# A change to a kernel

A Trainium2 kernel in raw Bass for eight cores. Each change is traced through the code before it is run; then its result is given, and at the end why.

## The inputs

From the reference program:

~~~python
D_MODEL = 1024
BATCH = 8
SEQ = 2048
DEPTH = 1
RET_HEADS = 4
RET_DK = 64
RET_DV = 128
RET_CHUNK = 128
RET_ROPE_BASE = 10000.0
SWA_HEADS = 8
SWA_KV_HEADS = 2
SWA_HEAD_DIM = 64
SWA_GROUP = SWA_HEADS // SWA_KV_HEADS
WINDOW = 128
SWA_BLOCK = WINDOW
NUM_BUCKETS = 32
MAX_DISTANCE = 128
RET_QK = RET_HEADS * RET_DK
RET_V = RET_HEADS * RET_DV
SWA_Q = SWA_HEADS * SWA_HEAD_DIM
SWA_KV = SWA_KV_HEADS * SWA_HEAD_DIM
D_MIX = RET_V + SWA_Q
SPLIT_SIZES = (RET_QK, RET_QK, RET_V, RET_V, SWA_Q, SWA_KV, SWA_KV, SWA_Q)
D_IN = sum(SPLIT_SIZES)
NORM_EPS = 1e-6
GN_EPS = 1e-5
NEG_INF = -1e30
def setup_inputs(seed: int = 0) -> dict:
    key = jax.random.key(seed)
    ks = jax.random.split(key, 9)
    f32 = jnp.float32
    x = jax.random.normal(ks[0], (BATCH, SEQ, D_MODEL), f32)
    norm_w = 1.0 + 0.02 * jax.random.normal(ks[1], (D_MODEL,), f32)
    w_in = jax.random.normal(ks[2], (D_MODEL, D_IN), f32) * D_MODEL ** -0.5
    ret_norm_w = 1.0 + 0.02 * jax.random.normal(ks[3], (RET_V,), f32)
    q_norm_w = 1.0 + 0.02 * jax.random.normal(ks[4], (SWA_HEAD_DIM,), f32)
    k_norm_w = 1.0 + 0.02 * jax.random.normal(ks[5], (SWA_HEAD_DIM,), f32)
    sinks = 0.5 * jax.random.normal(ks[6], (SWA_HEADS,), f32)
    rel_bias = 0.1 * jax.random.normal(ks[7], (NUM_BUCKETS, SWA_HEADS), f32)
    w_out = jax.random.normal(ks[8], (D_MIX, D_MODEL), f32) * D_MIX ** -0.5
    return {"x": x, "norm_w": norm_w, "w_in": w_in, "ret_norm_w": ret_norm_w,
            "q_norm_w": q_norm_w, "k_norm_w": k_norm_w, "sinks": sinks,
            "rel_bias": rel_bias, "w_out": w_out}
~~~

## The kernel

This version passes the check below. Parts that the changes do not touch are left out, as marked.

~~~python
import math
from contextlib import ExitStack
import numpy as np
import concourse.bass as bass
import concourse.mybir as mybir
from concourse.bass_utils import run_bass_kernel_spmd
F32 = mybir.dt.float32
BF16 = mybir.dt.bfloat16
AF = mybir.ActivationFunctionType
ALU = mybir.AluOpType
AX = mybir.AxisListType
D_MODEL = 1024
SEQ = 2048
NT = SEQ // 128
D_IN = 2816
N_CORES = 8
NORM_EPS = 1e-6
GN_EPS = 1e-5
C_QK, C_V, C_RG, C_SQ, C_SKV, C_SG = 0, 512, 1024, 1536, 2048, 2304
LEAD = 4
# ... lines 21 to 42 stand in the diff
    nf = np.maximum(n, 1).astype(np.float32)
    large = max_exact + (np.log(nf / np.float32(max_exact)) / np.float32(math.log(128 / max_exact))
                         * np.float32(32 - max_exact)).astype(np.int32)
    large = np.minimum(large, 31)
    return np.where(n < max_exact, n, large)
def _consts():
    c = {}
    c["ident"] = np.eye(128, dtype=np.float32)
    jj = np.arange(128)[:, None]
    ii = np.arange(128)[None, :]
    c["maskc"] = (ii >= jj).astype(np.float32)
    bk = _t5_bucket_np((127 - np.arange(256)) % 128)
    oh = np.zeros((32, 256), np.float32)
    oh[bk, np.arange(256)] = 1.0
    c["oh"] = np.tile(oh, (3, 1))
    half = 32
    inv_freq = 10000.0 ** (-np.arange(half, dtype=np.float64) / half)
    pos = np.arange(SEQ, dtype=np.float64)
    ang = pos[:, None] * inv_freq[None, :]
    h = np.arange(4, dtype=np.float64)
    gamma = 1.0 - np.exp2(-5.0 - h)
    s = np.concatenate([gamma[None, :] ** (pos[:, None] - SEQ // 2),
                        gamma[None, :] ** (SEQ // 2 - pos[:, None]) * (64.0 ** -0.5)], axis=1)
    rope = np.stack([np.cos(ang)[:, None, :] * s[:, :, None], np.sin(ang)[:, None, :] * s[:, :, None]], axis=1)
    c["rope"] = rope.reshape(SEQ, 512).astype(np.float32)
# ... lines 68 to 70 left out
def build_nc():
    nc = bass.Bass("TRN2", target_bir_lowering=False)
    def din(name, shape):
        return nc.dram_tensor(name, list(shape), F32, kind="ExternalInput").ap()
    x_d = din("x", [SEQ, D_MODEL])
    win_d = din("w_in", [D_MODEL, D_IN])
    wout_d = din("w_out", [D_MODEL, D_MODEL])
# ... lines 78 to 83 stand in the diff
            return es.enter_context(nc.sbuf_tensor("s_" + name, list(shape), dt))
        def sem(name):
            return es.enter_context(nc.semaphore(name))
        def sems(text):
            return [sem(name) for name in text.split()]
        w_in_bf = sb("w_in_bf", [128, 8, D_IN], BF16)
        w_out_bf = sb("w_out_bf", [128, 8, D_MODEL], BF16)
        par = sb("par", [128, P_N])
# ... lines 92 to 94 left out
        mtmp = sb("mtmp", [128, 8])
        eps6 = sb("eps6", [128, 1])
        eps5 = sb("eps5", [128, 1])
        oh_bf = sb("oh_bf", [96, 256], BF16)
        rb3 = sb("rb3", [96, 8], BF16)
# ... lines 100 to 106 stand in the diff
        ss = [sb(f"ss{i}", [128, 4]) for i in range(2)]
        xn = [sb(f"xn{i}", [128, D_MODEL], BF16) for i in range(2)]
        xT = [sb(f"xT{i}", [128, 8, 128], BF16) for i in range(NXT)]
        t1 = sb("t1", [128, 512])
        t2 = sb("t2", [128, 512])
        qkr = [sb(f"qkr{i}", [128, 512], BF16) for i in range(5)]
        qkT = [sb(f"qkT{i}", [128, 4, 128], BF16) for i in range(5)]
        vb = [sb(f"vb{i}", [128, 512], BF16) for i in range(5)]
        gates = sb("gates", [128, 1024])
# ... lines 116 to 124 left out
        ys = sb("ys", [128, 1024])
        mixed = sb("mixed", [128, D_MODEL], BF16)
        Pff = sb("Pff", [128, 1024])
        Pbf = [sb(f"Pbf{i}", [128, 512], BF16) for i in range(4)]
        den = [sb(f"den{i}", [128, 16]) for i in range(2)]
        mT = [sb(f"mT{i}", [128, 8, 128], BF16) for i in range(2)]
        gate_r, gate_s = gates[:, 0:512], gates[:, 512:1024]
        ybuf, gs2 = ys[:, 0:512], ys[:, 512:1024]
        Pf = [Pff[:, 0:512], Pff[:, 512:1024]]
        bank = [es.enter_context(nc.psum_tensor(f"p_b{i}", [128, 512], F32)) for i in range(8)]
# ... lines 135 to 141 stand in the diff
        P_QK = [bank[0], bank[1], bank[2], bank[7]]
        P_V = [bank[5], bank[6], bank[0], bank[1]]
        P_SQ = [bank[2], bank[5], bank[6], bank[7]]
        P_SKV = [bank[0], bank[1], bank[4], bank[3]]
        B_E = [bank[5], bank[6]]
# ... lines 147 to 152 left out
            return P_V[f] if f < LEAD else B_V
        def b_sq(f):
            return P_SQ[f] if f < LEAD else B_SQ
        def b_skv(f):
            return P_SKV[f] if f < LEAD else B_SKV
# ... lines 158 to 169 stand in the diff
        (a_sum, a_ln, a_rs, a_vb, a_sqq, a_sqk, a_vx, a_lnq, a_rq, a_qkT, a_gr, a_gs, a_qnT, a_p, a_lng, a_gn,
         a_e, a_es) = sems(
# ... lines 172 to 182 stand in the diff
            return tile[:, :].rearrange("p (h f d) -> p h f d", h=8, f=2)
        def wait_xT(engine, t):
            if t <= LEAD:
                engine.wait_ge(v_xT, 2 * t + 2)
            else:
                engine.wait_ge(d_xT[t % 2], 16 * ((t - LEAD - 1) // 2 + 1))
        def wait_qkT(engine, t):
            if t < LEAD:
                engine.wait_ge(a_qkT, t + 1)
            else:
                engine.wait_ge(d_qkT[t % 2], 16 * ((t - LEAD) // 2 + 1))
        def wait_qnT(engine, t):
            if t < LEAD:
# ... lines 196 to 218 stand in the diff
            def load_rot(t):
# ... lines 220 to 246 stand in the diff
            def turn_qn(f):
                sp.wait_ge(v_qn, f + 1)
                sp.wait_ge(v_kn, 2 * f + 2)
                if f > LEAD + 1:
                    sp.wait_ge(p_s, n_scores(f - LEAD))
                sp.dma_start_transpose(out=qknT[f % 6][:, :, :], in_=qkn[f % 2][:, :]).then_inc(d_qnT[f % 2], 16)
            def turn_ret(t):
                sp.wait_ge(g_mr, t + 1)
                if t > 1:
                    sp.wait_ge(p_o, 2 * t - 2)
                sp.dma_start_transpose(out=mT[t % 2][:, 0:4, :], in_=mixed[:, 0:512]).then_inc(d_mTr, 16)
            def turn_swa(t):
                sp.wait_ge(v_ms, 2 * t + 2)
                if t > 1:
                    sp.wait_ge(p_o, 2 * t - 2)
                sp.dma_start_transpose(out=mT[t % 2][:, 4:8, :], in_=mixed[:, 512:1024]).then_inc(d_mTs, 16)
# ... lines 263 to 290 stand in the diff
                    turn_swa(t - 1)
                if t + 7 < NT:
                    load_x(t + 7)
                if t + 6 < NT:
# ... lines 295 to 309 stand in the diff
            store(NT - 1, 0)
            store(NT - 1, 1)
            for i in range(2 * NXR):
# ... lines 313 to 319 stand in the diff
                    pe.wait_ge(v_kn, 2)
                    pe.wait_ge(a_vx, 1)
                for c in range(8):
                    ins = pe.transpose(T_X[t][:, c * 128:(c + 1) * 128], xn[t % 2][:, c * 128:(c + 1) * 128], ident[:, :])
                ins.then_inc(p_x, 1)
            def project(t, out, c0, n, done):
# ... lines 326 to 338 stand in the diff
            def proj_qk(f):
                if f > LEAD:
                    pe.wait_ge(v_qn, f)
                project(f, b_qk(f), C_QK, 512, p_qk)
            def proj_v(f):
                if f < 2:
                    pe.wait_ge(a_e, 2)
                if f == 2 or f == 3:
                    pe.wait_ge(v_rot, f - 1)
# ... lines 348 to 353 left out
                project(f, b_v(f), C_V, 512, p_v)
            def proj_sq(f):
                if f == 0:
                    pe.wait_ge(v_rot, 3)
                if f == 1 or f == 2:
                    pe.wait_ge(a_vb, f)
                if f == 3:
                    pe.wait_ge(v_rot, 4)
                if f >= LEAD:
                    pe.wait_ge(v_rot, f + 1)
                project(f, b_sq(f), C_SQ, 512, p_sq)
            def proj_skv(f):
# ... lines 366 to 373 left out
                project(f, b_skv(f), C_SKV, 256, p_skv)
            def proj_rg(t):
# ... lines 376 to 379 left out
                project(t, B_RG, C_RG, 512, p_rg)
            def proj_sg(t):
                if t == 0:
                    pe.wait_ge(v_kn, 2 * LEAD)
                    pe.wait_ge(a_vx, LEAD)
                if t > 0:
# ... lines 386 to 392 stand in the diff
                    pe.wait_ge(a_qkT, f - 1)
                for p in range(4):
                    ins = pe.transpose(T_QK[f][:, p * 128:(p + 1) * 128], qkr[f % 5][:, p * 128:(p + 1) * 128], ident[:, :])
                ins.then_inc(p_tqk, 1)
            def transpose_qn(f):
# ... lines 398 to 407 left out
            def scores_cur(t):
# ... lines 409 to 415 left out
                if t > 1:
                    pe.wait_ge(v_ot, 2 * t - 2)
                for g in range(2):
                    score(t, 0, g, B_SC[g])
            def scores_prev(t):
                pe.wait_ge(v_ms, 2 * t)
# ... lines 422 to 432 left out
            def ret_state(t):
# ... lines 434 to 438 left out
                for p in range(2):
                    ins = pe.matmul(B_KV[:, p * 256:(p + 1) * 256], qkr[t % 5][:, 256 + p * 128:256 + (p + 1) * 128],
# ... lines 441 to 455 left out
            def attend(t):
                pe.wait_ge(g_p, n_scores(t + 1))
                if t + 1 < NT:
                    pe.wait_ge(v_T, 2 * t + 2)
                for g in range(2):
                    if g == 1 and t == 0:
                        pe.wait_ge(a_qnT, LEAD)
                    if g == 1 and t > 0:
                        pe.wait_ge(v_ot, 2 * t - 1)
# ... lines 465 to 472 left out
            def out_proj(t, hf):
                if hf == 0 and t + 1 < NT:
                    pe.wait_ge(a_p, n_scores(t + 2))
                if hf == 0 and t + 1 == NT:
                    pe.wait_ge(v_ms, 2 * NT)
                if hf == 1 and t + 1 < NT:
                    pe.wait_ge(v_sT, 2 * t + 4)
# ... lines 480 to 491 stand in the diff
                        pe.wait_ge(d_mTs, 16 * (t + 1))
                    ins = pe.matmul(B_O[hf][:, :], mT[t % 2][:, c, :], w_out_bf[:, c, hf * 512:(hf + 1) * 512],
                                    start=c == 0, stop=c == 7)
                ins.then_inc(p_o, 1)
            pe.wait_ge(v_oh, 1)
            pe.wait_ge(v_rb, 2)
            for i in range(128):
                ins = pe.matmul(B_E[i // 64][:, (i % 64) * 8:(i % 64 + 1) * 8], oh_bf[:, 127 - i:255 - i], rb3[:, :],
                                start=True, stop=True)
                if i % 64 == 63:
                    ins.then_inc(p_e, 1)
# ... lines 503 to 513 stand in the diff
                transpose_qk(f)
            for f in range(LEAD):
                proj_sq(f)
            for f in range(LEAD):
                proj_skv(f)
# ... lines 519 to 550 left out
        def act_program(act):
            def norm_stat(t):
                act.wait_ge(dx[t % NXS], 16 * (t // NXS + 1))
                if 1 < t < LEAD + 3:
                    act.wait_ge(p_x, t - 1)
                if t >= LEAD + 3:
                    wait_xT(act, t - 2)
                act.activation(xn[t % 2][:, :], xs[t % NXS][:, :], AF.Square,
                               accum_out=ss[t % 2][:, 0:1]).then_inc(a_sum, 1)
                act.wait_ge(a_sum, t + 1)
                if t == 0:
                    act.wait_ge(v_set, 2)
                act.activation(ss[t % 2][:, 1:2], ss[t % 2][:, 0:1], AF.Ln, bias=eps6[:, 0:1],
                               scale=1.0 / D_MODEL).then_inc(a_ln, 1)
                act.wait_ge(a_ln, t + 1)
                act.activation(ss[t % 2][:, 2:3], ss[t % 2][:, 1:2], AF.Exp, scale=-0.5).then_inc(a_rs, 1)
            def bias_exp(half):
                act.wait_ge(p_e, half + 1)
                act.wait_ge(v_mt, 7)
                act.activation(EBp[:, :, half * 64:(half + 1) * 64].rearrange("p h i -> p i h"),
                               B_E[half][:, :].rearrange("p (i h) -> p i h", h=8), AF.Exp,
                               bias=mtmp[:, 5:6], scale=1.0).then_inc(a_e, 1)
# ... lines 573 to 587 left out
            def copy_sv(f):
                if f == 0:
                    act.wait_ge(g_set, 8)
# ... lines 591 to 594 left out
            def qk_norm(f):
                act.wait_ge(v_redq, f + 1)
                act.wait_ge(v_redk, f + 1)
                act.activation(ssq[f % 5][:, 10:20], ssq[f % 5][:, 0:10], AF.Ln, bias=eps6[:, 0:1],
                               scale=1.0 / 64).then_inc(a_lnq, 1)
# ... lines 600 to 602 left out
                act.activation(ssq[f % 5][:, 20:30], ssq[f % 5][:, 10:20], AF.Exp, scale=-0.5).then_inc(a_rq, 1)
# ... lines 604 to 611 left out
            def gate_ret(t):
                act.wait_ge(p_rg, t + 1)
                if t > 0:
                    act.wait_ge(g_mr, t)
                act.activation(gate_r, B_RG[:, :], AF.Silu).then_inc(a_gr, 1)
            def gate_swa(t):
                act.wait_ge(p_sg, t + 1)
                if t > 0:
                    act.wait_ge(g_gs, 2 * t)
                act.activation(gate_s, B_SG[:, :], AF.Silu).then_inc(a_gs, 1)
            def exps(t, which):
                for g in range(2):
                    n = n_scores(t) + 2 * which + g
                    act.wait_ge(p_s, n + 1)
                    if n > 1:
                        act.wait_ge(g_p, n - 1)
                    act.activation(Pf[n % 2], (B_SP if which else B_SC)[g][:, :], AF.Exp, bias=mtmp[:, 6:7],
                                   scale=1.0).then_inc(a_p, 1)
            def gn_norm(t):
                act.wait_ge(v_ag, t + 1)
                b = bmv[t % 2]
                act.activation(b[:, 8:12], b[:, 0:8].rearrange("p (h s) -> p h s", s=2)[:, :, 1], AF.Ln,
                               bias=eps5[:, 0:1], scale=1.0).then_inc(a_lng, 1)
# ... lines 635 to 637 left out
                act.activation(b[:, 12:16], b[:, 8:12], AF.Exp, scale=-0.5).then_inc(a_gn, 1)
            norm_stat(0)
            norm_stat(1)
            act.wait_ge(v_mt, 7)
            act.activation(esink[:, :], par[:, P_SK:P_SK + 8], AF.Exp, bias=mtmp[:, 4:5], scale=1.0).then_inc(a_es, 1)
            bias_exp(0)
            bias_exp(1)
            norm_stat(2)
            norm_stat(3)
# ... lines 647 to 655 stand in the diff
                qk_norm(f)
                if f + 1 < LEAD:
                    square_k(f + 1)
# ... lines 659 to 666 stand in the diff
                if f < NT:
# ... lines 668 to 675 stand in the diff
                    copy_sv(f)
                gn_norm(t)
                if f < NT:
                    qk_norm(f)
# ... lines 680 to 691 stand in the diff
                    dve.tensor_copy(xT[t][:, hf * 4:(hf + 1) * 4, :],
                                    T_X[t][:, hf * 512:(hf + 1) * 512].rearrange("p (c t) -> p c t", c=4)).then_inc(v_xT, 1)
            def rotate(f):
# ... lines 695 to 703 stand in the diff
                    dve.wait_ge(a_lnq, f - 4)
                dve.tensor_reduce(ssq[f % 5][:, 8:10], sqj[:, 512:640].rearrange("p (h d) -> p h d", h=2), AX.X,
                                  ALU.add).then_inc(v_redk, 1)
            def sum_q(f):
                dve.wait_ge(a_sqq, f + 1)
                if f > 4:
                    dve.wait_ge(a_lnq, f - 4)
                dve.tensor_reduce(ssq[f % 5][:, 0:8], sqj[:, 0:512].rearrange("p (h d) -> p h d", h=8), AX.X,
                                  ALU.add).then_inc(v_redq, 1)
            def scale_qk(f):
# ... lines 714 to 719 left out
                dve.tensor_tensor(qkn[f % 2][:, 0:512].rearrange("p (h g d) -> p h g d", h=4, g=2),
                                  b_sq(f)[:, :].rearrange("p (g h d) -> p h g d", g=2, h=4), rrq, ALU.mult).then_inc(v_qn, 1)
                if f == 0:
                    dve.wait_ge(v_kwq, 2)
                for g in range(2):
                    dve.scalar_tensor_tensor(qkn[f % 2][:, 512 + g * 64:512 + (g + 1) * 64], b_skv(f)[:, g * 64:(g + 1) * 64],
                                             ssq[f % 5][:, 28 + g:29 + g], kwq_bc[:, g * 64:(g + 1) * 64],
                                             ALU.mult, ALU.mult).then_inc(v_kn, 1)
            def mask_ret(t):
# ... lines 729 to 732 left out
                for hh in range(2):
                    dve.tensor_tensor(view[:, :, hh, :], B_PS[hh][:, 0:256].rearrange("p (a i) -> p a i", a=2),
                                      par[:, P_MC:P_MC + 128].unsqueeze(1).to_broadcast([128, 2, 128]),
                                      ALU.mult).then_inc(v_sT, 1)
            def update_state(t):
# ... lines 738 to 740 left out
                for hh in range(2):
# ... lines 742 to 745 left out
                    else:
                        dve.tensor_tensor(Tst[lo:lo + 64, :, :], Tst[lo:lo + 64, :, :], kv, ALU.add).then_inc(v_T, 1)
            def state_bf(t):
                if t == 0:
                    dve.wait_ge(g_set, 8)
# ... lines 751 to 767 left out
            def normalize(t):
                dve.wait_ge(a_gn, t + 1)
                if t > 0:
                    dve.wait_ge(g_mr, t)
                for h in range(4):
                    ins = dve.tensor_scalar(ybuf[:, h * 128:(h + 1) * 128], B_PR[:, h * 128:(h + 1) * 128],
                                            bmv[t % 2][:, 2 * h:2 * h + 1], bmv[t % 2][:, 12 + h:13 + h],
                                            ALU.subtract, ALU.mult)
                ins.then_inc(v_y, 1)
            def denominators(t, g):
# ... lines 778 to 781 left out
                if t > 1:
                    dve.wait_ge(g_gs, 2 * t - 2)
                dve.tensor_tensor(den[t % 2][:, g * 4:(g + 1) * 4], out[:, :, 64], esink[:, g * 4:(g + 1) * 4],
                                  ALU.add).then_inc(v_den, 1)
                dve.wait_ge(v_den, 2 * t + g + 1)
                dve.reciprocal(den[t % 2][:, 8 + g * 4:8 + (g + 1) * 4],
                               den[t % 2][:, g * 4:(g + 1) * 4]).then_inc(v_rec, 1)
            def mix_swa(t, g):
                dve.wait_ge(g_gs, 2 * t + g + 1)
# ... lines 791 to 793 left out
                dve.tensor_tensor(mixed[:, 512 + g * 256:512 + (g + 1) * 256].rearrange("p (h d) -> p h d", h=4),
                                  out[:, :, 0:64], gs2[:, g * 256:(g + 1) * 256].rearrange("p (h d) -> p h d", h=4),
                                  ALU.mult).then_inc(v_ms, 1)
            def residual(t, hf):
                dve.wait_ge(p_o, 2 * t + hf + 1)
                dve.wait_ge(dxr[t % NXR], 16 * (t // NXR + 1))
                dve.tensor_tensor(xr[t % NXR][:, hf * 512:(hf + 1) * 512], B_O[hf][:, :],
                                  xr[t % NXR][:, hf * 512:(hf + 1) * 512], ALU.add).then_inc(v_ot, 1)
            dve.memset(eps6[:, :], NORM_EPS).then_inc(v_set, 1)
            dve.memset(eps5[:, :], GN_EPS).then_inc(v_set, 1)
            dve.wait_ge(d_ohb, 16)
            dve.tensor_copy(oh_bf[:, :], t1[0:96, 0:256]).then_inc(v_oh, 1)
            rb, res = t1[0:96, 256:264], t1[0:96, 272:280]
            dve.tensor_copy(rb3[:, :], rb).then_inc(v_rbm, 1)
            dve.wait_ge(v_rbm, 1)
            dve.tensor_tensor(res, rb, rb3[:, :], ALU.subtract).then_inc(v_rbm, 1)
# ... lines 810 to 812 left out
            dve.tensor_tensor(res, res, rbm[:, :], ALU.subtract).then_inc(v_rbm, 1)
            dve.tensor_copy(rb3[32:64, :], rbm[32:64, :]).then_inc(v_rb, 1)
            dve.wait_ge(v_rbm, 4)
            dve.tensor_copy(rb3[64:96, :], t1[64:96, 272:280]).then_inc(v_rb, 1)
            dve.wait_ge(d_par, 16)
            dve.tensor_copy(ident[:, :], par[:, P_ID:P_ID + 128]).then_inc(v_ident, 1)
            qkw = t2[:, 0:64]
            dve.tensor_tensor(qkw, par[:, P_QW:P_QW + 64], par[:, P_KW:P_KW + 64], ALU.mult).then_inc(v_qkw, 1)
            dve.wait_ge(v_qkw, 1)
            dve.tensor_reduce(mtmp[:, 0:1], qkw, AX.X, ALU.max, apply_absolute_value=True).then_inc(v_mt, 1)
            dve.tensor_reduce(mtmp[:, 1:2], par[:, P_SK:P_SK + 8], AX.X, ALU.max).then_inc(v_mt, 1)
            dve.tensor_reduce(mtmp[:, 2:3], par[:, P_RB:P_RB + 256], AX.X, ALU.max).then_inc(v_mt, 1)
            for g in range(2):
                dve.tensor_scalar(kwq_bc[:, g * 64:(g + 1) * 64], qkw, 0.125, None, ALU.mult,
                                  ALU.bypass).then_inc(v_kwq, 1)
            dve.wait_ge(v_mt, 3)
            dve.tensor_scalar(mtmp[:, 5:6], mtmp[:, 2:3], -1.0, None, ALU.mult, ALU.bypass)
            dve.scalar_tensor_tensor(mtmp[:, 3:4], mtmp[:, 0:1], 8.0, mtmp[:, 2:3], ALU.mult, ALU.add).then_inc(v_mt, 1)
            dve.wait_ge(v_mt, 4)
            dve.scalar_tensor_tensor(mtmp[:, 4:5], mtmp[:, 3:4], mtmp[:, 1:2], mtmp[:, 1:2], ALU.max,
                                     ALU.max).then_inc(v_mt, 1)
            dve.wait_ge(v_mt, 5)
# ... lines 835 to 871 stand in the diff
            scale_qk(0)
# ... lines 873 to 897 stand in the diff
                if t + 1 < NT:
                    state_bf(t)
                if f < NT:
                    sum_q(f)
                    sum_k(f)
                normalize(t)
                if t > 0:
                    residual(t - 1, 0)
# ... lines 906 to 913 stand in the diff
                denominators(t, 1)
# ... lines 915 to 935 stand in the diff
                    pool.wait_ge(p_kv, f - LEAD)
                a, b, o = halves(t1), halves(t2), halves(qkr[f % 5])
                pool.tensor_tensor(o[:, :, 0, :], a[:, :, 0, :], b[:, :, 1, :], ALU.subtract).then_inc(g_qkr, 1)
                pool.tensor_tensor(o[:, :, 1, :], a[:, :, 1, :], b[:, :, 0, :], ALU.add).then_inc(g_qkr, 1)
            def weigh_scores(t, which):
                EB = EBp if which else EBc
                if t == 0:
                    pool.wait_ge(v_ebc, 1)
                if t == 1 and which:
                    pool.wait_ge(v_ebp, 1)
                if t > 0:
                    pool.wait_ge(p_pv, 2 * t)
                for g in range(2):
                    n = n_scores(t) + 2 * which + g
                    pool.wait_ge(a_p, n + 1)
                    pool.tensor_tensor(Pbf[2 * g + which][:, :], Pf[n % 2],
                                       EB[:, g * 4:(g + 1) * 4, :].rearrange("p h i -> p (h i)"),
                                       ALU.mult).then_inc(g_p, 1)
            def mix_ret(t):
# ... lines 955 to 958 left out
                pool.tensor_tensor(mixed[:, 0:512], ybuf, gate_r, ALU.mult).then_inc(g_mr, 1)
            def gate_den(t, g):
                pool.wait_ge(v_rec, 2 * t + g + 1)
                pool.wait_ge(a_gs, t + 1)
                if t > 0:
                    pool.wait_ge(v_ms, 2 * t)
                pool.tensor_tensor(gs2[:, g * 256:(g + 1) * 256].rearrange("p (h d) -> p h d", h=4),
                                   gate_s[:, g * 256:(g + 1) * 256].rearrange("p (h d) -> p h d", h=4),
                                   den[t % 2][:, 8 + g * 4:8 + (g + 1) * 4].unsqueeze(2).to_broadcast([128, 4, 64]),
                                   ALU.mult).then_inc(g_gs, 1)
            for i in range(2):
# ... lines 970 to 1024 stand in the diff
            block.vector(dve_program)
            block.gpsimd(pool_program)
            block.sync(sp_program)
    return nc
_CONSTS = None
def kernel(x, norm_w, w_in, ret_norm_w, q_norm_w, k_norm_w, sinks, rel_bias, w_out):
    global _CONSTS
    if _CONSTS is None:
        _CONSTS = _consts()
    f = lambda a: np.ascontiguousarray(np.asarray(a, dtype=np.float32))
# ... lines 1035 to 1044 stand in the diff
    in_maps = [dict(shared, x=np.ascontiguousarray(x[i])) for i in range(N_CORES)]
    res = run_bass_kernel_spmd(nc, in_maps, core_ids=list(range(N_CORES)))
    return np.stack([np.asarray(r["out"], dtype=np.float32).reshape(SEQ, D_MODEL) for r in res.results], axis=0)
~~~

## The check

Each version is built for the chip and then run in the instruction-level simulator with its race detector on. The run must end, and the outputs must be finite and agree with the reference within bounds. A version can fail by a data race, a semaphore race, a deadlock, NaN or inf, wrong values, a read of memory that it has not written, or a refusal by the build. The simulator fills memory that was never written with NaN and refuses most reads of bytes that still belong to an earlier tile. The race detector takes semaphore waits and drains, with what follows from them, as order. Queue order serves between TensorE's matmuls and transposes, except in the row-tile case below; on another engine it does not order a compute instruction's write after an earlier compute instruction's read, whatever the distance. It also counts as data races, when nothing orders them, two engines on one PSUM bank and 32-partition quadrant, reads included; two matmuls from different row tiles of one tiling mode into one bank and quadrant; and two Pool instructions in which different Q7 cores both read or both write the same 16 partitions, the cores being counted from each operand's start partition. A wait on an engine's compute instruction covers its earlier compute instructions. Most reads of SBUF or PSUM bytes last written under another tensor's name are refused, padding included.

## Change 1, to the kernel above

~~~diff
--- before.py
+++ after.py
@@ -21,22 +21,9 @@
 NXS = 4
 NXR = 3
 NXT = 7
-P_NW, P_RW, P_QW, P_KW, P_SK, P_RB, P_ID, P_MC, P_N = 0, 8, 16, 80, 144, 152, 408, 536, 664
-W_FRONT = [(0, c0, 512, c, 2) for c0 in (C_QK, C_V, C_SQ) for c in (0, 2, 4, 6)]
-W_FRONT += [(0, C_SKV, 256, c, 4) for c in (0, 4)]
-W_GATES = [(0, c0, 512, c, 2) for c0 in (C_RG, C_SG) for c in (0, 2, 4, 6)]
-W_OUT = [(1, c0, 512, c, 2) for c0 in (0, 512) for c in (0, 2, 4, 6)]
-PIECES = W_FRONT + W_GATES + W_OUT
-N_FRONT = len(W_FRONT)
-LATE_SLOTS = (0, 1, 2, 3, 5, 6)
-def piece_slot(n):
-    return n % 10 if n < N_FRONT else LATE_SLOTS[(n - N_FRONT) % 6]
-def slot_turn(n):
-    return sum(piece_slot(m) == piece_slot(n) for m in range(n + 1))
-def casts_done(n):
-    return sum(p[4] // 2 for p in PIECES[:n + 1])
-def pieces_of(matrix, c0):
-    return [n for n, p in enumerate(PIECES) if p[0] == matrix and p[1] == c0]
+P_RW, P_QW, P_KW, P_SK, P_RB, P_ID, P_MC, P_N = 0, 4, 68, 132, 140, 396, 524, 652
+PIECES = [(C_QK, 512, c, 2) for c in (0, 2, 4, 6)] + [(c0, 512, c, 4) for c0 in (C_V, C_SQ) for c in (0, 4)]
+PIECES += [(C_SKV, 256, 0, 8)] + [(c0, 512, c, 4) for c0 in (C_RG, C_SG) for c in (0, 4)]
 def _t5_bucket_np(n):
     n = np.asarray(n, dtype=np.int32)
     max_exact = 16
@@ -78,6 +65,7 @@
     par_d = din("par", [128, P_N])
     ohb_d = din("ohb", [96, 264])
     rope_d = din("rope", [SEQ, 512])
+    nwb_d = din("nwb", [128, D_MODEL])
     out_d = nc.dram_tensor("out", [SEQ, D_MODEL], F32, kind="ExternalOutput").ap()
     with ExitStack() as es:
         def sb(name, shape, dt=F32):
@@ -100,7 +88,8 @@
         rbm = sb("rbm", [96, 8], BF16)
         EBc = sb("EBc", [128, 8, 128])
         EBp = sb("EBp", [128, 8, 128])
-        st = [sb(f"st{i}", [128, D_MODEL]) for i in range(4)]
+        wr = [sb(f"wr{i}", [128, D_MODEL]) for i in range(3)]
+        nwb = sb("nwb", [128, D_MODEL])
         xs = [sb(f"xs{i}", [128, D_MODEL]) for i in range(NXS)]
         xr = [sb(f"xr{i}", [128, D_MODEL]) for i in range(NXR)]
         rt = [sb(f"rt{i}", [128, 512]) for i in range(4)]
@@ -135,7 +124,6 @@
         def bank_bf(i):
             return bank[i][:, :].bitcast(BF16)
         Tst = par[:, P_RB:P_RB + 256].rearrange("p (a e) -> p a e", a=2)
-        wslot = [st[0], st[1], st[2], st[3], xr[0], xr[1], xr[2], Pff, gates, ys]
         B_QK, B_V, B_SQ, B_SKV, B_RG, B_SG = bank[0], bank[1], bank[0], bank[1], bank[2], bank[3]
         B_SC, B_SP, B_PS = [bank[6], bank[4]], [bank[5], bank[7]], [bank[6], bank[4]]
         B_KV, B_PR, B_O, B_PV = bank[5], bank[4], [bank[7], bank[6]], [bank[5], bank[7]]
@@ -158,12 +146,14 @@
         dx = [sem(f"x_in{i}") for i in range(NXS)]
         dxr = [sem(f"x_again{i}") for i in range(NXR)]
         drt = [sem(f"rope_in{i}") for i in range(4)]
-        dw = [sem(f"weights_in{i}") for i in range(10)]
+        dw = [sem(f"weights_in{i}") for i in range(len(PIECES))]
+        dwo = [sem(f"wout_swa_in{i}") for i in range(2)]
+        dwr = [sem(f"wout_ret_in{i}") for i in range(4)]
         d_xT = [sem(f"xT_in{i}") for i in range(2)]
         d_qkT = [sem(f"qkT_in{i}") for i in range(2)]
         d_qnT = [sem(f"qnT_in{i}") for i in range(2)]
         d_mTr, d_mTs = sems("mT_ret mT_swa")
-        d_par, d_ohb = sems("par_in ohb_in")
+        d_par, d_ohb, d_nwb = sems("par_in ohb_in nwb_in")
         d_out = [sem(f"out{i}") for i in range(2 * NXR)]
         (p_e, p_x, p_qk, p_v, p_sq, p_skv, p_tqk, p_rg, p_sg, p_tqn, p_s, p_ps, p_kv, p_pr, p_pv, p_o) = sems(
             "pe_bias pe_xT pe_qk pe_v pe_sq pe_skv pe_qkT pe_rg pe_sg pe_qnT pe_s pe_ps pe_kv pe_pr pe_pv pe_o")
@@ -172,11 +162,11 @@
             "act_sum act_ln act_rs act_vb act_sqq act_sqk act_vext act_lnq act_rq act_qkT act_gr act_gs act_qnT "
             "act_P act_lng act_gn act_E act_esink")
         (v_set, v_ident, v_oh, v_rb, v_rbm, v_xT, v_rot, v_redq, v_redk, v_qn, v_kn, v_sT, v_T, v_Tb, v_bn, v_ag, v_y, v_den,
-         v_rec, v_ms, v_ot, v_qkw, v_mt, v_kwq, v_ebc, v_ebp, v_cast) = sems(
+         v_rec, v_ms, v_ot, v_qkw, v_mt, v_kwq, v_ebc, v_ebp, v_cast, v_xn, v_qkr) = sems(
             "dve_set dve_ident dve_oh dve_rb dve_rbm dve_xT dve_rot dve_redq dve_redk dve_qn dve_kn dve_sT dve_T dve_Tb dve_bn "
-            "dve_ag dve_y dve_den dve_rec dve_ms dve_ot dve_qkw dve_mt dve_kwq dve_EBc dve_EBp dve_cast")
-        g_set, g_xn, g_qkr, g_p, g_mr, g_gs, g_cast = sems(
-            "pool_set pool_xn pool_qkr pool_P pool_mr pool_gs pool_cast")
+            "dve_ag dve_y dve_den dve_rec dve_ms dve_ot dve_qkw dve_mt dve_kwq dve_EBc dve_EBp dve_cast "
+            "dve_xn dve_qkr")
+        g_set, g_qkr, g_p, g_mr, g_gs = sems("pool_set pool_qkr pool_P pool_mr pool_gs")
         def rot_view(table):
             return table.rearrange("p (h d) -> p h d", h=8).unsqueeze(2).to_broadcast([128, 8, 2, 32])
         def halves(tile):
@@ -196,23 +186,20 @@
                 engine.wait_ge(a_qnT, t + 1)
             else:
                 engine.wait_ge(d_qnT[t % 2], 16 * ((t - LEAD) // 2 + 1))
-        def cast_operands(n, k):
-            matrix, c0, cols, first, _ = PIECES[n]
-            c = first + k
-            out = (w_out_bf if matrix else w_in_bf)[:, c, c0:c0 + cols]
-            scale = P_RW if matrix else P_NW
-            return out, wslot[piece_slot(n)][:, k * cols:(k + 1) * cols], par[:, scale + c:scale + c + 1]
+        def wait_xn(engine, t):
+            engine.wait_ge(v_xn, t + 1)
+        def wait_qkr(engine, f):
+            if f < LEAD:
+                engine.wait_ge(v_qkr, 2 * f + 2)
+            else:
+                engine.wait_ge(g_qkr, 2 * (f - LEAD) + 2)
         def sp_program(sp):
             def load_x(t):
                 if t >= NXS:
-                    sp.wait_ge(g_xn, t - NXS + 1)
+                    wait_xn(sp, t - NXS)
                 sp.dma_start(out=xs[t % NXS][:, :], in_=x_d[t * 128:(t + 1) * 128, :]).then_inc(dx[t % NXS], 16)
             def load_xr(t):
-                if t < NXR:
-                    last = max(n for n in range(len(PIECES)) if piece_slot(n) == 4 + t)
-                    sp.wait_ge(v_cast, casts_done(last))
-                    sp.wait_ge(g_cast, casts_done(last))
-                else:
+                if t >= NXR:
                     sp.wait_ge(d_out[2 * (t % NXR)], 16 * (t // NXR))
                     sp.wait_ge(d_out[2 * (t % NXR) + 1], 16 * (t // NXR))
                 sp.dma_start(out=xr[t % NXR][:, :], in_=x_d[t * 128:(t + 1) * 128, :]).then_inc(dxr[t % NXR], 16)
@@ -220,27 +207,21 @@
                 if t >= 4:
                     sp.wait_ge(v_rot, t - 3)
                 sp.dma_start(out=rt[t % 4][:, :], in_=rope_d[t * 128:(t + 1) * 128, :]).then_inc(drt[t % 4], 16)
-            def load_w(matrix, c0):
-                for n in pieces_of(matrix, c0):
-                    _, _, cols, first, chunks = PIECES[n]
-                    before = [m for m in range(n) if piece_slot(m) == piece_slot(n)]
-                    if before:
-                        sp.wait_ge(v_cast, casts_done(before[-1]))
-                        sp.wait_ge(g_cast, casts_done(before[-1]))
-                    src = (wout_d if matrix else win_d).rearrange("(c p) n -> p c n", p=128)
-                    sp.dma_start(out=wslot[piece_slot(n)][:, :].rearrange("p (c n) -> p c n", c=chunks),
-                                 in_=src[:, first:first + chunks, c0:c0 + cols]).then_inc(dw[piece_slot(n)], 16)
+            def load_wr(c):
+                if c >= 3:
+                    sp.wait_ge(v_cast, c - 2)
+                sp.dma_start(out=wr[c % 3][:, :], in_=wout_d[c * 128:(c + 1) * 128, :]).then_inc(dwr[c], 16)
             def store(t, hf):
                 sp.wait_ge(v_ot, 2 * t + hf + 1)
                 sp.dma_start(out=out_d[t * 128:(t + 1) * 128, hf * 512:(hf + 1) * 512],
                              in_=xr[t % NXR][:, hf * 512:(hf + 1) * 512]).then_inc(d_out[2 * (t % NXR) + hf], 16)
             def turn_x(t):
-                sp.wait_ge(g_xn, t + 1)
+                wait_xn(sp, t)
                 if t >= NXT:
                     sp.wait_ge(p_sg, t - NXT + 1)
                 sp.dma_start_transpose(out=xT[t % NXT][:, :, :], in_=xn[t % 2][:, :]).then_inc(d_xT[t % 2], 16)
             def turn_qk(f):
-                sp.wait_ge(g_qkr, 2 * f + 2)
+                wait_qkr(sp, f)
                 if f > LEAD:
                     sp.wait_ge(p_pr, f - LEAD)
                 sp.dma_start_transpose(out=qkT[f % 5][:, :, :], in_=qkr[f % 5][:, :]).then_inc(d_qkT[f % 2], 16)
@@ -263,28 +244,22 @@
             load_x(0)
             sp.dma_start(out=t1[0:96, 0:264], in_=ohb_d).then_inc(d_ohb, 16)
             sp.dma_start(out=par[:, :], in_=par_d).then_inc(d_par, 16)
+            sp.dma_start(out=nwb[:, :], in_=nwb_d).then_inc(d_nwb, 16)
             load_x(1)
-            load_w(0, C_QK)
+            load_x(2)
             load_rot(0)
-            load_x(2)
-            load_rot(1)
             load_x(3)
-            load_w(0, C_V)
-            load_rot(2)
-            load_rot(3)
-            load_w(0, C_SQ)
-            load_w(0, C_SKV)
+            for t in range(1, 4):
+                load_rot(t)
             load_x(4)
+            load_x(5)
             load_rot(4)
-            load_w(0, C_RG)
-            load_x(5)
-            load_w(0, C_SG)
             turn_x(LEAD + 1)
             load_x(6)
-            load_w(1, 0)
             load_xr(0)
+            for c in range(3):
+                load_wr(c)
             load_rot(5)
-            load_w(1, 512)
             for t in range(NT):
                 f = t + LEAD
                 if t > 0:
@@ -295,15 +270,17 @@
                     load_rot(t + 6)
                 if t + 1 < NT:
                     load_xr(t + 1)
-                if f < NT:
-                    turn_qk(f)
                 if f + 2 < NT:
                     turn_x(f + 2)
+                if f < NT:
+                    turn_qk(f)
                 if t > 0:
                     store(t - 1, 0)
                 turn_ret(t)
                 if f < NT:
                     turn_qn(f)
+                if t == 0:
+                    load_wr(3)
                 if t > 0:
                     store(t - 1, 1)
             turn_swa(NT - 1)
@@ -313,7 +290,7 @@
                 sp.wait_ge(d_out[i], 16 * len(range(i // 2, NT, NXR)))
         def pe_program(pe):
             def transpose_x(t):
-                pe.wait_ge(g_xn, t + 1)
+                wait_xn(pe, t)
                 if t == 2 or t == 3:
                     pe.wait_ge(v_xT, 2 * (t - 1))
                 if t == LEAD:
@@ -326,13 +303,9 @@
                 wait_xT(pe, t)
                 for c in range(8):
                     if t == 0:
-                        last = [m for m in pieces_of(0, c0) if PIECES[m][3] <= c][-1]
-                        half = PIECES[last][4] // 2
-                        k = c - PIECES[last][3]
-                        if k < half:
-                            pe.wait_ge(v_cast, casts_done(last) - half + k + 1)
-                        if k >= half:
-                            pe.wait_ge(g_cast, casts_done(last) - half + k - half + 1)
+                        for m, piece in enumerate(PIECES):
+                            if piece[0] == c0 and piece[2] == c:
+                                pe.wait_ge(dw[m], 16)
                     ins = pe.matmul(out[:, 0:n], xT[t % NXT][:, c, :], w_in_bf[:, c, c0:c0 + n],
                                     start=c == 0, stop=c == 7)
                 ins.then_inc(done, 1)
@@ -386,7 +359,7 @@
                     pe.wait_ge(a_gs, t)
                 project(t, B_SG, C_SG, 512, p_sg)
             def transpose_qk(f):
-                pe.wait_ge(g_qkr, 2 * f + 2)
+                wait_qkr(pe, f)
                 if f == 0 or f == 1:
                     pe.wait_ge(v_xT, 2 * (f + 3))
                 if f == 2 or f == 3:
@@ -480,12 +453,10 @@
                 if hf == 1 and t + 1 == NT:
                     pe.wait_ge(v_ot, 2 * t)
                 for c in range(8):
-                    if t == 0:
-                        last = [m for m in pieces_of(1, hf * 512) if PIECES[m][3] <= c][-1]
-                        if c % 2 == 0:
-                            pe.wait_ge(v_cast, casts_done(last))
-                        if c % 2 == 1:
-                            pe.wait_ge(g_cast, casts_done(last))
+                    if t == 0 and c < 4:
+                        pe.wait_ge(v_cast, c + 1)
+                    if t == 0 and c == 4:
+                        pe.wait_ge(dwo[hf], 16)
                     if c == 0:
                         pe.wait_ge(d_mTr, 16 * (t + 1))
                     if c == 4:
@@ -503,11 +474,11 @@
             pe.wait_ge(v_ident, 1)
             transpose_x(0)
             transpose_x(1)
+            transpose_x(2)
             proj_qk(0)
             proj_qk(1)
-            transpose_x(2)
+            transpose_x(3)
             proj_qk(2)
-            transpose_x(3)
             proj_qk(3)
             for f in range(LEAD):
                 proj_v(f)
@@ -647,9 +618,10 @@
             for f in range(LEAD):
                 copy_v(f)
                 copy_qkT(f)
+            norm_stat(4)
+            norm_stat(5)
             for f in range(LEAD):
                 square_q(f)
-            norm_stat(4)
             square_k(0)
             copy_sv(0)
             for f in range(LEAD):
@@ -659,8 +631,8 @@
                     copy_sv(f + 1)
                 if f > 0:
                     copy_qnT(f - 1)
-            norm_stat(5)
             copy_qnT(3)
+            norm_stat(6)
             for t in range(NT):
                 f = t + LEAD
                 exps(t, 0)
@@ -668,8 +640,8 @@
                     copy_v(f)
                 if t > 0:
                     exps(t, 1)
-                if f + 2 < NT:
-                    norm_stat(f + 2)
+                if f + 3 < NT:
+                    norm_stat(f + 3)
                 if f < NT:
                     square_q(f)
                     square_k(f)
@@ -680,12 +652,16 @@
                 gate_ret(t)
                 gate_swa(t)
         def dve_program(dve):
-            def cast(n):
-                half = PIECES[n][4] // 2
-                dve.wait_ge(dw[piece_slot(n)], 16 * slot_turn(n))
-                for k in range(half):
-                    out, landed, scale = cast_operands(n, k)
-                    dve.tensor_scalar(out, landed, scale, None, ALU.mult, ALU.bypass).then_inc(v_cast, 1)
+            def cast_wr(c):
+                dve.wait_ge(dwr[c], 16)
+                dve.tensor_scalar(w_out_bf[:, c, :], wr[c % 3][:, :], par[:, P_RW + c:P_RW + c + 1], None, ALU.mult,
+                                  ALU.bypass).then_inc(v_cast, 1)
+            def norm_x(t):
+                dve.wait_ge(a_rs, t + 1)
+                if t == 0:
+                    dve.wait_ge(d_nwb, 16)
+                dve.scalar_tensor_tensor(xn[t % 2][:, :], xs[t % NXS][:, :], ss[t % 2][:, 2:3], nwb[:, :], ALU.mult,
+                                         ALU.mult).then_inc(v_xn, 1)
             def copy_xT(t):
                 dve.wait_ge(p_x, t + 1)
                 for hf in range(2):
@@ -695,9 +671,15 @@
                 dve.wait_ge(p_qk, f + 1)
                 dve.wait_ge(drt[f % 4], 16 * (f // 4 + 1))
                 if f > 0:
-                    dve.wait_ge(g_qkr, 2 * f)
+                    wait_qkr(dve, f - 1)
                 dve.tensor_tensor(halves(t1), halves(b_qk(f)), rot_view(rt[f % 4][:, 0:256]), ALU.mult)
                 dve.tensor_tensor(halves(t2), halves(b_qk(f)), rot_view(rt[f % 4][:, 256:512]), ALU.mult).then_inc(v_rot, 1)
+            def rotate_early(f):
+                rotate(f)
+                dve.wait_ge(v_rot, f + 1)
+                a, b, o = halves(t1), halves(t2), halves(qkr[f % 5])
+                dve.tensor_tensor(o[:, :, 0, :], a[:, :, 0, :], b[:, :, 1, :], ALU.subtract).then_inc(v_qkr, 1)
+                dve.tensor_tensor(o[:, :, 1, :], a[:, :, 1, :], b[:, :, 0, :], ALU.add).then_inc(v_qkr, 1)
             def sum_k(f):
                 dve.wait_ge(a_sqk, f + 1)
                 if f > 4:
@@ -835,37 +817,26 @@
             dve.tensor_tensor(mtmp[:, 6:7], mtmp[:, 2:3], mtmp[:, 4:5], ALU.subtract).then_inc(v_mt, 1)
             dve.wait_ge(v_mt, 6)
             dve.tensor_scalar(mtmp[:, 4:5], mtmp[:, 4:5], -1.0, None, ALU.mult, ALU.bypass).then_inc(v_mt, 1)
-            qk, v_, sq, skv = pieces_of(0, C_QK), pieces_of(0, C_V), pieces_of(0, C_SQ), pieces_of(0, C_SKV)
-            rg, sg = pieces_of(0, C_RG), pieces_of(0, C_SG)
+            norm_x(0)
+            norm_x(1)
             copy_xT(0)
-            cast(qk[0])
+            norm_x(2)
             copy_xT(1)
-            cast(qk[1])
-            cast(qk[2])
-            cast(qk[3])
-            rotate(0)
-            rotate(1)
+            norm_x(3)
             copy_xT(2)
-            cast(v_[0])
-            cast(v_[1])
+            rotate_early(0)
             copy_xT(3)
-            rotate(2)
-            cast(v_[2])
-            cast(v_[3])
-            rotate(3)
-            cast(sq[0])
+            rotate_early(1)
             dve.wait_ge(a_e, 2)
             dve.tensor_tensor(EBc[:, :, :], EBp[:, :, :],
                               par[:, P_MC:P_MC + 128].unsqueeze(1).to_broadcast([128, 8, 128]), ALU.mult).then_inc(v_ebc, 1)
-            cast(sq[1])
+            rotate_early(2)
             dve.wait_ge(v_ebc, 1)
             dve.tensor_tensor(EBp[:, :, :], EBp[:, :, :], EBc[:, :, :], ALU.subtract).then_inc(v_ebp, 1)
-            cast(sq[2])
-            cast(sq[3])
-            cast(skv[0])
+            rotate_early(3)
             sum_q(0)
-            cast(skv[1])
             sum_q(1)
+            norm_x(4)
             sum_q(2)
             sum_q(3)
             sum_k(0)
@@ -873,25 +844,18 @@
             sum_k(1)
             scale_qk(1)
             copy_xT(LEAD)
-            cast(rg[0])
             sum_k(2)
             scale_qk(2)
-            cast(rg[1])
+            norm_x(5)
             sum_k(3)
             scale_qk(3)
-            cast(rg[2])
-            cast(rg[3])
             for t in range(NT):
                 f = t + LEAD
                 if f < NT:
                     rotate(f)
-                if t == 0:
-                    cast(sg[0])
-                    cast(sg[1])
+                if f + 2 < NT:
+                    norm_x(f + 2)
                 mask_ret(t)
-                if t == 0:
-                    cast(sg[2])
-                    cast(sg[3])
                 if t + 1 < NT:
                     update_state(t)
                 stats(t)
@@ -906,8 +870,8 @@
                 if f < NT:
                     scale_qk(f)
                 if t == 0:
-                    for n in pieces_of(1, 0):
-                        cast(n)
+                    cast_wr(0)
+                    cast_wr(1)
                 if t > 0:
                     residual(t - 1, 1)
                 denominators(t, 0)
@@ -915,21 +879,11 @@
                 mix_swa(t, 0)
                 mix_swa(t, 1)
                 if t == 0:
-                    for n in pieces_of(1, 512):
-                        cast(n)
+                    cast_wr(2)
+                    cast_wr(3)
             residual(NT - 1, 0)
             residual(NT - 1, 1)
         def pool_program(pool):
-            def cast(n):
-                half = PIECES[n][4] // 2
-                pool.wait_ge(dw[piece_slot(n)], 16 * slot_turn(n))
-                for k in range(half, 2 * half):
-                    out, landed, scale = cast_operands(n, k)
-                    pool.tensor_scalar(out, landed, scale, 1.0, ALU.mult, ALU.mult).then_inc(g_cast, 1)
-            def scale_x(t):
-                pool.wait_ge(a_rs, t + 1)
-                pool.tensor_scalar(xn[t % 2][:, :], xs[t % NXS][:, :], ss[t % 2][:, 2:3], 1.0, ALU.mult,
-                                   ALU.mult).then_inc(g_xn, 1)
             def rotate(f):
                 pool.wait_ge(v_rot, f + 1)
                 if f > LEAD:
@@ -970,55 +924,24 @@
                 pool.memset(Tb[i][:, :, :], 0.0).then_inc(g_set, 1)
             for i in range(6):
                 pool.memset(vext[i][:, :, :], 1.0).then_inc(g_set, 1)
-            pool.wait_ge(d_par, 16)
-            qk, v_, sq, skv = pieces_of(0, C_QK), pieces_of(0, C_V), pieces_of(0, C_SQ), pieces_of(0, C_SKV)
-            rg, sg = pieces_of(0, C_RG), pieces_of(0, C_SG)
-            scale_x(0)
-            cast(qk[0])
-            scale_x(1)
-            cast(qk[1])
-            cast(qk[2])
-            cast(qk[3])
-            rotate(0)
-            rotate(1)
-            scale_x(2)
-            cast(v_[0])
-            scale_x(3)
-            cast(v_[1])
-            cast(v_[2])
-            rotate(2)
-            cast(v_[3])
-            rotate(3)
-            for n in sq + skv:
-                cast(n)
-            scale_x(4)
-            for n in rg:
-                cast(n)
-            scale_x(5)
+            win = win_d.rearrange("(c p) n -> p c n", p=128)
+            for n, (c0, cols, first, chunks) in enumerate(PIECES):
+                pool.dma_start(out=w_in_bf[:, first:first + chunks, c0:c0 + cols],
+                               in_=win[:, first:first + chunks, c0:c0 + cols]).then_inc(dw[n], 16)
+            wout = wout_d.rearrange("(c p) n -> p c n", p=128)
+            for hf in range(2):
+                pool.dma_start(out=w_out_bf[:, 4:8, hf * 512:(hf + 1) * 512],
+                               in_=wout[:, 4:8, hf * 512:(hf + 1) * 512]).then_inc(dwo[hf], 16)
             for t in range(NT):
                 f = t + LEAD
-                if t == 0:
-                    for n in sg[0:2]:
-                        cast(n)
                 weigh_scores(t, 0)
                 if f < NT:
                     rotate(f)
-                if t == 0:
-                    for n in sg[2:4]:
-                        cast(n)
                 if t > 0:
                     weigh_scores(t, 1)
-                if f + 2 < NT:
-                    scale_x(f + 2)
-                if t == 0:
-                    for n in pieces_of(1, 0):
-                        cast(n)
                 mix_ret(t)
                 gate_den(t, 0)
                 gate_den(t, 1)
-                if t == 0:
-                    for n in pieces_of(1, 512):
-                        cast(n)
         with nc.Block() as block:
             block.tensor(pe_program)
             block.scalar(act_program)
@@ -1035,10 +958,10 @@
     row = lambda a: np.broadcast_to(f(a).reshape(1, -1), (128, np.size(a)))
     x = f(x)
     par = np.concatenate([
-        f(norm_w).reshape(8, 128).T, f(ret_norm_w).reshape(4, 128).T, np.ones((128, 4), np.float32),
+        f(ret_norm_w).reshape(4, 128).T,
         row(q_norm_w), row(k_norm_w), row(sinks), row(rel_bias), _CONSTS["ident"], _CONSTS["maskc"]], axis=1)
     shared = {
-        "w_in": f(w_in), "w_out": f(w_out), "par": np.ascontiguousarray(par), "rope": _CONSTS["rope"],
+        "w_in": f(w_in), "w_out": f(w_out), "nwb": np.ascontiguousarray(row(norm_w)), "par": np.ascontiguousarray(par), "rope": _CONSTS["rope"],
         "ohb": np.ascontiguousarray(np.concatenate([_CONSTS["oh"], np.tile(f(rel_bias), (3, 1))], axis=1)),
     }
     nc = build_nc()
~~~

### Trace

1. Hunks in the diff's order.
- Constants: `P_NW` goes and `par` is repacked. `PIECES` becomes 4+4+1+4 = 13 entries.
- New DRAM input `nwb`; `st` x4 becomes `wr` x3 plus SBUF `nwb`; `wslot` goes.
- Semaphores: `dw` 13, `dwo` 2, `dwr` 4, `d_nwb`, `v_xn`, `v_qkr` come; `g_xn`, `g_cast` go.
- Helpers `wait_xn` and `wait_qkr`; SP load order; `load_wr`; `turn_x` goes before `turn_qk`.
- PE: weight waits on `dw`, `dwo`, `v_cast`; `transpose_x(2)` and `(3)` move earlier.
- ACT: `norm_stat` runs one tile further ahead.
- DVE: `cast_wr`, `norm_x`, `rotate_early`; weight casts go.
- Pool: casts and `scale_x` go; 15 casting DMAs come.
- Host: `par` and `nwb` are packed.

2. Packing. 4+64+64+8+256+128+128 = 652 = `P_N`; starts are 0, 4, 68, 132, 140, 396, 524. These match the host's concatenation. `row(norm_w)` is [128,1024], matching `nwb_d`. Norm weights now multiply x by column, the row index of `w_in`. `w_out` chunks 0..3 take `ret_norm_w`; chunks 4..7 formerly took ones and now take none. Values agree apart from rounding.

3. Space and semaphores. Four 4 KiB buffers replace four, and `par` shrinks by 48 bytes. The printed semaphore lists add up to 115, below the 256 on the core, of which some are reserved.

4. Casting DMAs. `w_in_bf[:, first:first + chunks, c0:c0 + cols]` is bf16 from fp32 DRAM, issued on `pool`. The Trainium skill (DMA: Bandwidth & Descriptors) ties cast during DMA to the GpSimd queue, so this is legal. Partitions come from dim 0 and the runs are contiguous. Each DMA has its own semaphore.
Does PE wait for every chunk? At t = 0 the loop waits when `piece[2] == c`: QK at c = 0, 2, 4, 6; V, SQ, RG, SG at 0, 4; SKV at 0 for all 8 chunks. Later tiles follow on the same engine. `w_out_bf` chunks 4..7 wait `dwo[hf]` at c = 4. Closed.

5. `cast_wr`. `load_wr(0..2)` fill `wr[0..2]`; `load_wr(3)` reuses slot 0 after `v_cast` >= 1. PE waits `v_cast` >= c+1 for c < 4. Could SP and DVE block each other? SP reaches `load_wr(3)` after `turn_qn(4)`, which needs `scale_qk(4)`; DVE runs `cast_wr(0)` directly afterwards. `cast_wr(3)` follows `mix_swa(0, 1)`. `out_proj(0,0)` now needs it at c = 3, but at c = 4 it already needed `d_mTs`, hence `v_ms` >= 2 from that same mix. No new cycle arises there.

6. `norm_x` memory. It writes `xn[t % 2]`, reading `xs`, `ss` and `nwb`. It waits `a_rs` >= t+1, and ACT had waited `dx` before that, so the load is covered; `d_nwb` is waited at t = 0.
Are old readers of `xn` finished? `norm_stat(2)` waits `p_x` >= 1; `norm_stat(6)` waits `p_x` >= 5, which is `transpose_x(4)`; `norm_stat(7)` goes to `wait_xT(act, 5)`, `d_xT[1]` >= 16, the DMA reading `xn[1]`. That also covers `ss[1]`, since `turn_x(5)` waited `v_xn` >= 6. For t = 15: `wait_xT(13)` needs 16*(8//2+1) = 80, the fifth transpose (5, 7, 9, 11, 13). Correct.
`load_x(t)` waits `v_xn` >= t-3, after both readers of the slot. Successive transposes on one `d_xT` are ordered: `norm_x(7)` follows `norm_stat(7)`, which waited for `turn_x(5)`.

7. Startup progress. ACT runs `norm_stat(0)`, `(1)`, the bias exps, then 2 and 3. DVE runs `norm_x(0)`, `norm_x(1)`, `copy_xT(0)`, `norm_x(2)`, `copy_xT(1)`, `norm_x(3)`, `copy_xT(2)`, `rotate_early(0)`. PE transposes 0, 1, 2 and then does `proj_qk(0)`, `(1)`. `transpose_x(2)` needs `v_xn` 3 and `v_xT` 2, both before DVE's first `p_qk` wait. `transpose_x(3)` needs `v_xT` 4; `copy_xT(3)` follows `rotate_early(0)`, which needs from PE only `proj_qk(0)`. It progresses.
ACT's `norm_stat(5)` before `square_q(0)` needs `p_x` 4 and `load_x(5)`, which needs `v_xn` 2. Both come before DVE's `sum_q(0)`. `norm_stat(6)` needs `load_x(6)`, behind `turn_x(5)`, which needs `norm_x(5)` after `scale_qk(2)`; ACT has done `norm_stat(5)` long before. Closed.

8. Loop progress. `norm_x(t+6)` in DVE iteration t uses `norm_stat(t+6)` from ACT iteration t-1 (for t = 0, before the loop). That needs `load_x(t+6)`, SP iteration t-1, and `turn_x(t+4)`, SP iteration t-2. For t = 5: `norm_stat(11)` in ACT iteration 4, `load_x(11)` in SP iteration 4, `turn_x(9)` in SP iteration 3. `turn_x(t+6)` waits `p_sg` >= t, a projection of the previous tile. SP iteration t starts with `turn_swa(t-1)`, needing the previous DVE iteration only.
Ends: `norm_stat` reaches 15 at t = 8, `norm_x` and `turn_x` at t = 9. Counts match.

9. `rotate_early`. `t1` and `t2` are written, `v_rot` >= f+1 is waited and covers both writes, then `qkr[f]` is written with two `v_qkr` increments. The next rotate waits `wait_qkr(dve, f - 1)`: 2, 4, 6, then 8 for f = 4; for f = 5, `g_qkr` >= 2. So no rewrite of `t1` overtakes a read. Pool's first `rotate(4)` makes `g_qkr` 2, and SP waits 2*(4-4)+2 = 2. Pool's write to `qkr[0]` at f = 5 waits `p_kv` >= 1, after PE read it.
`rotate(0)` over the setup data in `t1`: DVE waits `p_qk`; PE had waited `v_rb` 2, which covers the reads. The reads of `qkw` in `t2` precede the waited `v_mt` steps.

10. Did the removed cast waits order PSUM reuse? Printed waits remain: `proj_v(2)` on bank 0 waits `v_rot` 1; `proj_sq(0)` on bank 2 waits `v_rot` 3; `proj_sq(3)` on bank 7 waits `v_rot` 4; `proj_sg(0)` on bank 3 waits `v_kn` 8. The first waits of `proj_rg(0)` and `proj_skv` are left out, as are the `T_X` banks. `transpose_x(2)` and `(3)` keep `v_xT` waits, consistent with two alternating banks outside `P_QK`.
For `proj_rg(0)`, the old `rg` casts came after `scale_qk(1)` on DVE and gave order against `scale_qk(0)`'s reading of bank 2. Whether an explicit wait also stands there is not visible. No printed line shows a conflict.

11. Former aliases `xr`, `Pff`, `gates`, `ys` lose their staging writers. `load_xr(0..2)` therefore need no wait, and the others are written by their ordinary producers before use: `gates` by Silu, `Pff` by Exp, `ybuf` by `normalize`, `gs2` by Pool.
DVE operands are legal: `xs`, `nwb` and `ss` all start at partition 0, with fp32 pointer scalars.

12. Weighing. No fault follows from printed lines. The riskiest new access is `norm_x` writing `xn[t % 2]` over a slot that a transposing DMA reads; `wait_xT(act, t - 2)` followed by the `a_rs` wait closes it. What remains is the hidden waits of step 10. The forecast is a pass.

Verdict before the run: it passes the check (chance of passing: 80 in 100).

### Result

The version passed the check. It also gave the right result on a Trainium2 chip.

## Why change 1 passed

A near version deadlocked:

~~~text
DeadlockException: Deadlock detected!
simulate(): machine quiescent with 5 timeline(s) still parked — deadlock:
  Core 0: ACT waits for DVE, DVE waits for ACT.
  Core 0: ACT is stuck at I-2384 (EventSemaphore, just before kernel.py:552): dve_redq (Sem188) is 2 and must be >= 3. DVE I-3167 (TensorReduce, kernel.py:692) would add 1, but comes 3 instructions after I-3164, where DVE is stuck; 13 more instructions would add to it.
  Core 0: DVE is stuck at I-3164 (EventSemaphore, just before kernel.py:662): act_rs (Sem165) is 4 and must be >= 5. ACT I-2392 (Activation, kernel.py:536) would add 1, but comes 8 instructions after I-2384, where ACT is stuck; 11 more instructions would add to it.
[cut]
~~~

From that version to this one:

~~~diff
--- before.py
+++ after.py
@@ -261,5 +261,4 @@
                 load_wr(c)
             load_rot(5)
-            load_wr(3)
             for t in range(NT):
                 f = t + LEAD
@@ -281,4 +280,6 @@
                 if f < NT:
                     turn_qn(f)
+                if t == 0:
+                    load_wr(3)
                 if t > 0:
                     store(t - 1, 1)
@@ -618,7 +619,8 @@
                 copy_v(f)
                 copy_qkT(f)
+            norm_stat(4)
+            norm_stat(5)
             for f in range(LEAD):
                 square_q(f)
-            norm_stat(4)
             square_k(0)
             copy_sv(0)
@@ -630,5 +632,4 @@
                 if f > 0:
                     copy_qnT(f - 1)
-            norm_stat(5)
             copy_qnT(3)
             norm_stat(6)
~~~

The easiest place to break was startup, where ACT feeds DVE and DVE feeds ACT, each in program order. DVE runs `sum_q(1)`, `norm_x(4)`, `sum_q(2)`, and `norm_x(4)` waits `a_rs` >= 5, which only `norm_stat(4)` supplies. Here ACT calls `norm_stat(4)` and `norm_stat(5)` before `square_q(0)`. They need `p_x` 3 and 4 and loads whose buffers are freed by `v_xn` 1 and 2, all reachable before DVE's `sum_q(0)`.

The near version called `norm_stat(4)` after all four `square_q`. Its ACT stuck on `dve_redq` >= 3 at I-2384. With `act_rs` at 4, its next producer I-2392 is the `Exp` that ends `norm_stat(4)`. That call is seven instructions, four waits and three activations, so it begins at I-2386, and the stuck wait two instructions before it belongs to the call ahead, `square_q(3)`. The body of `square_q` is left out, but `sum_q` reads the one buffer `sqj`, and the repair moves `norm_stat(4)` across the four `square_q` calls alone. DVE I-3164 is `norm_x(4)`, with `sum_q(2)` 3 instructions on.

A second cycle stood there, not run on its own: `norm_stat(5)` came after `qk_norm(3)`, which waits `v_redk` >= 4, while DVE reaches `sum_k(3)` only after `norm_x(5)`. The same move removes it. The diff also moves `load_wr(3)` on SP, which has no part in the cycle of ACT and DVE that the message reports.

The deciding rule comes from the code and the message: a wait blocks everything behind it on its engine, so a producer must not stand behind a wait whose release stands at or behind its own consumer.

The trace in hindsight. The forecast was right. Step 7 decided it with "`norm_stat(5)` before `square_q(0)`" and the `p_x` 4 and `v_xn` 2 needs, but it never set `norm_x(4)` between `sum_q(1)` and `sum_q(2)`, so the reason for the order was missed. Step 8 is false where `turn_swa(t-1)` is "needing the previous DVE iteration only": beyond tile 1 it also waits `p_o`, as `turn_swa(2)` needs `p_o` >= 2 from PE. Step 10 rested on left-out lines for `proj_rg`, `proj_skv` and `T_X`, and guessed "two alternating banks". The pass settles that no bank conflict was found there in the simulator; the chip run separately gave the right result.

To carry over. When a producer and its consumer move on two in-order engines that also feed each other through a single buffer, write both programs side by side and check that each producer stands ahead of every wait whose release stands at or behind its consumer.
